# A change to a kernel

A Trainium2 kernel in raw Bass. Each change is traced through the code before it is run; then its result is given, and at the end why.

## The inputs

From the reference program:

~~~python
D_MODEL = 2048
BATCH = 1
SEQ = 256
DEPTH = 1
CHUNK = 64
Q_BLOCK = 128
D_MIX = D_MODEL
A_HEADS = 8
A_DK = 64
A_DV = 2 * A_DK
A_WIDTH = A_HEADS * A_DV
B_HEADS = 4
B_WIDTH = D_MIX - A_WIDTH
B_DV = B_WIDTH // B_HEADS
B_DK = B_DV // 2
GATE_RANK = 16
GATE_TAU = 16.0
N_BUCKETS = 32
MAX_DISTANCE = 256
N_GROUPS = 4
EXPERTS_PER_GROUP = 8
N_EXPERTS = N_GROUPS * EXPERTS_PER_GROUP
TOP_K = 2
D_EXPERT = D_MODEL // 4
MOE_BLOCK = 128
EPS = 1e-6
NEG_INF = -1e30
SZ_QA = A_HEADS * 2 * A_DK
SZ_KA = A_HEADS * 2 * A_DK
SZ_VA = A_WIDTH
SZ_QB = B_HEADS * B_DK
SZ_KB = B_HEADS * B_DK
SZ_VB = B_WIDTH
SZ_RB = B_WIDTH
SZ_ZB = GATE_RANK
D_IN = SZ_QA + SZ_KA + SZ_VA + SZ_QB + SZ_KB + SZ_VB + SZ_RB + SZ_ZB
kernel_name = "hybrid_diffattn_gla_hmoe_block"
_drawn_inputs = setup_inputs
def setup_inputs(seed: int = 0) -> dict:
    key = jax.random.key(seed)
    ks = jax.random.split(key, 26)
    f32 = jnp.float32
    nrm = lambda k, shape, s: jax.random.normal(k, shape, f32) * s
    gain = lambda k, shape: 1.0 + 0.05 * jax.random.normal(k, shape, f32)
    D, L = D_MODEL, DEPTH
    return {
        "x": nrm(ks[0], (BATCH, SEQ, D), 1.0),
        "c": nrm(ks[1], (BATCH, D), 1.0),
        "rel_bias": nrm(ks[2], (N_BUCKETS, A_HEADS), 0.5),
        "w_ada": nrm(ks[3], (L, D, 6 * D), 0.5 * D ** -0.5),
        "b_ada": nrm(ks[4], (L, 6 * D), 0.02),
        "g_pre_mix": gain(ks[5], (L, D)),
        "g_post_mix": gain(ks[6], (L, D)),
        "w_in": nrm(ks[7], (L, D, D_IN), D ** -0.5),
        "w_alpha": nrm(ks[8], (L, GATE_RANK, B_HEADS * B_DK), GATE_RANK ** -0.5),
        "b_alpha": nrm(ks[9], (L, B_HEADS * B_DK), 0.1),
        "lam_q1": nrm(ks[10], (L, A_DK), 0.1),
        "lam_k1": nrm(ks[11], (L, A_DK), 0.1),
        "lam_q2": nrm(ks[12], (L, A_DK), 0.1),
        "lam_k2": nrm(ks[13], (L, A_DK), 0.1),
        "g_sub_a": gain(ks[14], (L, A_DV)),
        "g_norm_b": gain(ks[15], (L, B_DV)),
        "w_out": nrm(ks[16], (L, D_MIX, D), D_MIX ** -0.5),
        "g_pre_ffn": gain(ks[17], (L, D)),
        "g_post_ffn": gain(ks[18], (L, D)),
        "w_router_g": nrm(ks[19], (L, D, N_GROUPS), D ** -0.5),
        "b_router_g": nrm(ks[20], (L, N_GROUPS), 0.01),
        "w_router_e": nrm(ks[21], (L, D, N_EXPERTS), D ** -0.5),
        "b_router_e": nrm(ks[22], (L, N_EXPERTS), 0.01),
        "w1": nrm(ks[23], (L, N_EXPERTS, D, D_EXPERT), D ** -0.5),
        "w3": nrm(ks[24], (L, N_EXPERTS, D, D_EXPERT), D ** -0.5),
        "w2": nrm(ks[25], (L, N_EXPERTS, D_EXPERT, D), D_EXPERT ** -0.5),
    }
def setup_inputs(seed=0):
    import zlib
    import numpy as np
    out = dict(_drawn_inputs(seed))
    spreads = {}
    factors = {'lam_q1': 4.51, 'g_post_ffn': 3.868, 'b_router_g': 8.0, 'b_router_e': 3.975}
    for name, (base, spread) in spreads.items():
        noise = np.random.default_rng([zlib.crc32(name.encode()), seed]).standard_normal(out[name].shape)
        drawn = base * np.exp(spread * noise) if base else spread * noise
        out[name] = __import__('jax').numpy.asarray(drawn.astype(out[name].dtype))
    for name, factor in factors.items():
        out[name] = (out[name] * factor).astype(out[name].dtype)
    return out
~~~

## The kernel

This version passes the check below. Parts that the changes do not touch are left out, as marked.

~~~python
import math
from contextlib import ExitStack
import numpy as np
import concourse.bass as bass
from concourse import mybir
D = 2048
S = 256
P = 128
TT = S // P
KD = D // P
CHUNK = 64
A_HEADS, A_DK, A_DV = 8, 64, 128
B_HEADS, B_DK, B_DV = 4, 128, 256
GATE_RANK, GATE_TAU = 16, 16.0
N_BUCKETS, MAX_DISTANCE = 32, 256
N_GROUPS, PER_GROUP = 4, 8
NE = N_GROUPS * PER_GROUP
F = D // 4
D_IN = 3 * 1024 + 2 * 512 + 2 * 1024 + GATE_RANK
EPS = 1e-6
LAM_INIT = 0.8 - 0.6 * math.exp(-0.3 * 0)
NEG = -1e30
ROWS = 32
MAX_TILES = NE + (2 * S - NE) // ROWS + 1
UNIT = 8192
REL = 2 * S - 1
SKEW = 384
C_ID, C_LT, C_SUF, C_ONE, C_IOTA, C_THR, C_TOK, C_NH, C_HALF, C_BKT = 0, 128, 256, 384, 512, 544, 552, 554, 558, 560
C_KEEP = C_BKT
C_ALL = C_BKT + 512
ORDER = [0, 2, 4, 1, 3, 5, 7, 6, 8, 9, 10, 11]
TRANSPOSED = {0, 1, 2, 3, 6}
ATT = 2 * A_HEADS
HEADS_READY = [6, 12]
MODS = [0, 1, 2, 3, 4, 5]
def head_block(i):
    g = i // 4
    return 4 * (g // 2) + i % 4, g % 2
def t5_bucket(rel):
    nb = N_BUCKETS // 2
    exact = nb // 2
    n = np.abs(rel)
    nf = np.maximum(n, 1).astype(np.float32)
    large = exact + (np.log(nf / exact) / math.log(MAX_DISTANCE / exact) * (nb - exact)).astype(np.int32)
    return np.where(rel > 0, nb, 0) + np.where(n < exact, n, np.minimum(large, nb - 1))
# ... lines 46 to 58 left out
    rel = np.arange(REL) - (S - 1)
# ... lines 60 to 87 left out
def build(nc, a, out):
    f32, i32, u32 = mybir.dt.float32, mybir.dt.int32, mybir.dt.uint32
    ALU, ACT, AX = mybir.AluOpType, mybir.ActivationFunctionType, mybir.AxisListType
    SCHED = schedule()
    STREAM = [s for s in SCHED if s[0] in ("ada", "wout") or (s[0] == "proj" and s[2] == 0)]
    SLOT = {s[:3]: (n % 3, n // 3) for n, s in enumerate(STREAM)}
    ctx = ExitStack()
    with ctx:
        def sb(name, shape, dt=f32):
            return ctx.enter_context(nc.sbuf_tensor(name, shape, dt))
        def sem(name):
            return ctx.enter_context(nc.semaphore(name))
        def dram(name, shape, dt=f32):
            return nc.dram_tensor(name, shape, dt, kind="Internal")
        stream = sb("stream", [P, 5, UNIT])
        resid = sb("resid", [P, TT, D])
        acc = sb("acc", [P, D])
        wk = sb("wk", [P, 4096])
        cst = sb("cst", [P, C_KEEP])
        wr = sb("wr", [P, KD, N_GROUPS + NE])
# ... lines 108 to 111 left out
        mod = sb("mod", [P, 6, KD])
        gsub = sb("gsub", [P, 1])
        gnb = sb("gnb", [P, 2])
        lamv = sb("lamv", [P, 8])
        st = sb("st", [P, 96])
        cums = sb("cums", [1, NE + 1], i32)
        slots = sb("slots", [P, 2 * TT], u32)
        pairs = sb("pairs", [P, 2 * TT, 2], i32)
        idx = sb("idx", [ROWS, 2], i32)
        gate = sb("gate", [P, 2])
        ident = cst[:, C_ID:C_ID + P]
        ones = cst[:, C_ONE:C_ONE + P]
        def view(t, lo, n, c):
            return t[:, lo:lo + n * c].rearrange("p (n c) -> p n c", n=n)
# ... lines 126 to 140 left out
        wzb = view(s3, 7168, KD, GATE_RANK)
        relb, relrow, lamw = wk[0:N_BUCKETS, 3584:3592], wk[0:A_HEADS, 3600:3984], wk[:, 0:256]
        g1b = wk[:, 0:D]
        xg, xe = wk[0:ROWS, 0:D], view(wk, 2048, KD, ROWS)
        ab, eh, hid, ye = wk[:, 2560:2816], view(wk, 2816, 2, 64), view(wk, 2944, 2, 64), wk[:, 3072:3584]
        RSHAPES = dict(L=(TT, 36), g8=(TT, 8), gm=(TT, 8), gi=(TT, 8), ng=(TT, 1), gf=(TT, 1), sel=(TT, 4), eg=(TT, 4, 8), es=(TT, 8),
                       em=(TT, 8), ei=(TT, 8), d2=(TT, 1), ef=(TT, 2), ex=(TT, 2), oh=(TT, 2, NE), M=(TT, NE), w=(TT, 2), e2=(TT, 1),
                       gs=(TT, 1), ge=(TT, 4), cnt=(NE,), cmp=(NE, 8), nt=(NE,), zero=(NE,), cum=(NE,), base=(NE,), pos=(TT, NE), sf=(TT, 2))
        def R(name):
            lo = sum(int(np.prod(v)) for k, v in RSHAPES.items() if list(RSHAPES).index(k) < list(RSHAPES).index(name))
            shape = RSHAPES[name]
            v = s3[:, lo:lo + int(np.prod(shape))]
            if name in ("gi", "ei"):
                v = v.bitcast(u32)
            if len(shape) == 2:
                v = v.rearrange("p (a b) -> p a b", a=shape[0])
            if len(shape) == 3:
                v = v.rearrange("p (a b c) -> p a b c", a=shape[0], b=shape[1])
            return v
        def fin_rows(j):
            return stream[:, 0, D * j:D * j + D]
        ps = ctx.enter_context(nc.psum_tensor("ps", [P, 8, 512], f32))
        def bank(b, *dims):
            if not dims:
                return ps[:, b, :]
            return ps[:, b, 0:dims[0] * dims[1]].rearrange("p (n c) -> p n c", n=dims[0])
        skew = dram("skew", [A_HEADS, P, SKEW])
        gdram = dram("gdram", [2, P, KD])
        h2d = dram("h2d", [S, D])
        slot_tab = dram("slot_tab", [MAX_TILES, ROWS, 2], i32)
        ys = dram("ys", [MAX_TILES * ROWS, D])
        c_in, const_in, x_in, par_in, late_in = sem("c_in"), sem("const_in"), sem("x_in"), sem("par_in"), sem("late_in")
        bias_in, skew_out = sem("bias_in"), sem("skew_out")
        unit_in = [sem(f"unit_in{i}") for i in range(3)]
        ada_done = sem("ada_done")
        act_c, dve_c, pool_c = sem("act_chain"), sem("dve_chain"), sem("pool_chain")
        relrow_ps, relrow_sb, masked = sem("relrow_ps"), sem("relrow_sb"), sem("masked")
        c_exp, ye_zero, ys_zero = sem("c_exp"), sem("ye_zero"), sem("ys_zero")
        xsq, xr, xn = sem("xsq"), sem("xr"), sem("xn")
        xT_ps, xT_sb = sem("xT_ps"), sem("xT_sb")
        mod_ps, mod_sb = sem("mod_ps"), sem("mod_sb")
# ... lines 182 to 190 left out
        rb_exp, rb_sb, gla_sq, gla_rs, gla_sb = sem("rb_exp"), sem("rb_sb"), sem("gla_sq"), sem("gla_rs"), sem("gla_sb")
        glaT_ps, glaT_sb = sem("glaT_ps"), sem("glaT_sb")
        g_sb, g1_out, g2_out, g1_in, g2_in, xre_in = sem("g_sb"), sem("g1_out"), sem("g2_out"), sem("g1_in"), sem("g2_in"), sem("xre_in")
        y_tot, y_sum, y_rs, x1_sb, x1_sq, x1_rs, h2_sb, h2_out = sem("y_tot"), sem("y_sum"), sem("y_rs"), sem("x1_sb"), sem("x1_sq"), sem("x1_rs"), sem("h2_sb"), sem("h2_out")
        h2T_ps, h2T_dve, h2T_act = sem("h2T_ps"), sem("h2T_dve"), sem("h2T_act")
        log_ps, g_max, r_exp1, e_max, r_exp2, m_sb, rank_ps, route_sb, tab_out, tab_zero = (
            sem("log_ps"), sem("g_max"), sem("r_exp1"), sem("e_max"), sem("r_exp2"), sem("m_sb"), sem("rank_ps"),
            sem("route_sb"), sem("tab_out"), sem("tab_zero"))
        w1_in, w3_in, w2_in = [sem("w1_in0"), sem("w1_in1")], [sem("w3_in0"), sem("w3_in1")], sem("w2_in")
        idx_in, xg_in, gate_in = sem("idx_in"), sem("xg_in"), sem("gate_in")
        xe_ps, xe_t, xe_sb, ab_ps, ab_sb, h_ps, h_exp, h_t, hid_sb, ye_ps, ye_sb, ye_out = (
            sem("xe_ps"), sem("xe_t"), sem("xe_sb"), sem("ab_ps"), sem("ab_sb"), sem("h_ps"), sem("h_exp"), sem("h_t"),
            sem("hid_sb"), sem("ye_ps"), sem("ye_sb"), sem("ye_out"))
        fin_in, fin_sum, fin_sq, fin_rs, fin_sb, fin_out = (
            [sem("fin_in0"), sem("fin_in1")], sem("fin_sum"), sem("fin_sq"), sem("fin_rs"), sem("fin_sb"), sem("fin_out"))
        w_ada = a["w_ada"].rearrange("l (p k) (m n) -> (l p) k m n", p=P, m=6)
        w_in = a["w_in"].rearrange("l (p k) n -> (l p) k n", p=P)
        w_out = a["w_out"].rearrange("l (k p) n -> (l p) k n", p=P)
# ... lines 209 to 212 left out
        out_d = out.rearrange("b (t p) d -> (b p) t d", p=P)
        def row_bcast(ap, n):
            return bass.AP(tensor=ap.tensor, offset=ap.offset, ap=[[0, P], [1, n]])
        def DECAY(n, h):
            return 32 + 8 * (n // 2) + 2 * h + n % 2
        def vec(ap):
            return ap.rearrange("l (p k) -> (l p) k", p=P)
# ... lines 220 to 237 left out
        def w_unit(e, t):
            return t[bass.ds(e, 1)].rearrange("e p n -> (e p) n")
        block = ctx.enter_context(nc.Block())
        @block.sync
        def _(sp):
            def wait_used(item):
                if item[0] == "ada":
                    sp.wait_ge(ada_done, 4 * MODS.index(item[1]) + item[2] + 1)
                elif item[0] == "proj":
                    sp.wait_ge(proj_ps, 2 * item[1] + 2)
                else:
                    sp.wait_ge(proj_ps, 24 + 2 * item[1] + 2)
            for n, item in enumerate(STREAM):
                s = n % 3
                if n >= 3:
                    wait_used(STREAM[n - 3])
                dst = stream[:, s, :]
                if item[0] == "ada":
                    _, m, q = item
                    sp.dma_start(dst.rearrange("p (k n) -> p k n", k=4), w_ada[:, 4 * q:4 * q + 4, m, :]).then_inc(unit_in[s], 16)
                elif item[0] == "proj":
                    c = ORDER[item[1]]
                    sp.dma_start(dst.rearrange("p (k n) -> p k n", k=KD), w_in[:, :, 512 * c:512 * c + 512]).then_inc(unit_in[s], 16)
                else:
                    u = item[1]
                    sp.dma_start(dst.rearrange("p (k n) -> p k n", k=KD), w_out[:, :, 512 * u:512 * u + 512]).then_inc(unit_in[s], 16)
            for n in range(len(STREAM) - 3, len(STREAM)):
                wait_used(STREAM[n])
                if n % 3 == 0:
                    sp.dma_start(W1[0], w1[0]).then_inc(w1_in[0], 16)
                elif n % 3 == 1:
                    sp.dma_start(W1[1], w1[1]).then_inc(w1_in[1], 16)
                else:
                    sp.dma_start(W3[0], w3[0]).then_inc(w3_in[0], 16)
            sp.wait_ge(proj_ps, 24 + 8)
            sp.dma_start(W2.rearrange("p (k n) -> p k n", k=4), w2[0]).then_inc(w2_in, 16)
            sp.wait_ge(route_sb, 1)
            sp.dma_start(W3[1], w3[1]).then_inc(w3_in[1], 16)
            done = sp.value_load(cums[0:1, 1:2], min_val=1, max_val=MAX_TILES)
            sp.wait_ge(ye_ps, done)
            sp.dma_start(W2.rearrange("p (k n) -> p k n", k=4), w2[1]).then_inc(w2_in, 16)
            with sp.Fori(1, NE // 2) as i:
                for b in range(2):
                    e = 2 * i + b
                    done = sp.value_load(cums[0:1, bass.ds(e - 1, 1)], min_val=1, max_val=MAX_TILES)
                    sp.wait_ge(ye_ps, done)
                    sp.dma_start(W1[b], w_unit(e, w1)).then_inc(w1_in[b], 16)
                    sp.dma_start(W3[b], w_unit(e, w3)).then_inc(w3_in[b], 16)
                    done = sp.value_load(cums[0:1, bass.ds(e, 1)], min_val=1, max_val=MAX_TILES)
                    sp.wait_ge(ye_ps, done)
                    sp.dma_start(W2.rearrange("p (k n) -> p k n", k=4),
                                 w2[bass.ds(e, 1)].rearrange("e p k n -> (e p) k n")).then_inc(w2_in, 16)
        @block.tensor
        def _(pe):
            pe.wait_ge(const_in, 32)
            pe.wait_ge(par_in, 16 * len(params))
# ... lines 294 to 444 left out
            nc.tensor.matmul(rk[:, 1, :], lt, R("M")[:, 1, :], start=False, stop=True)
            nc.tensor.matmul(rk[:, 2, :], ones, R("M")[:, 0, :], start=True, stop=False)
            nc.tensor.matmul(rk[:, 2, :], ones, R("M")[:, 1, :], start=False, stop=True).then_inc(rank_ps, 1)
            pe.wait_ge(route_sb, 1)
            with pe.Fori(0, NE // 2) as i:
                for b in range(2):
                    lo = pe.value_load(cums[0:1, bass.ds(2 * i + b, 1)], min_val=0, max_val=MAX_TILES)
                    hi = pe.value_load(cums[0:1, bass.ds(2 * i + b + 1, 1)], min_val=1, max_val=MAX_TILES)
# ... lines 453 to 455 left out
                    a13 = [W1[b].rearrange("p (k f) -> p k f", k=KD), W3[b].rearrange("p (k f) -> p k f", k=KD)]
                    w2v = W2.rearrange("p (k n) -> p k n", k=4)
                    with pe.Fori(lo, hi) as t:
                        pe.wait_ge(xg_in, 16 * t + 16)
                        pe.nop(nofuse=True)
                        for k in range(KD):
                            last = nc.tensor.transpose(bank(0, KD, ROWS)[:, k, :], xg[:, k::KD], ident[0:ROWS, 0:ROWS])
                        last.then_inc(xe_ps, 1)
                        pe.wait_ge(xe_sb, t + 1)
                        for k in range(KD):
                            for g in range(4):
                                last = nc.tensor.matmul(bank(1)[32 * g:32 * g + 32, 0:256], xe[:, k, :], a13[g // 2][:, k, 256 * (g % 2):256 * (g % 2) + 256],
                                                        start=(k == 0), stop=(k == KD - 1))
                        last.then_inc(ab_ps, 1)
                        pe.wait_ge(ab_sb, t + 1)
                        for c in range(2):
                            last = nc.tensor.transpose(bank(2, 2, P)[:, c, :], ab[:, P * c:P * c + P], ident)
                        last.then_inc(h_ps, 1)
                        pe.wait_ge(hid_sb, t + 1)
                        pe.wait_ge(w2_in, 32 * i + 16 * b + 16)
                        for k in range(4):
                            for g in range(4):
                                last = nc.tensor.matmul(bank(3)[32 * g:32 * g + 32, :], hid[:, k % 2, 32 * (k // 2):32 * (k // 2) + 32], w2v[:, k, 512 * g:512 * g + 512],
                                                        start=(k == 0), stop=(k == 3))
                        last.then_inc(ye_ps, 1)
        @block.vector
        def _(dve):
            n_c = [0]
            def step(ins):
                ins.then_inc(dve_c, 1)
                n_c[0] += 1
            def settle():
                dve.wait_ge(dve_c, n_c[0])
            def link(ins):
                step(ins)
                settle()
            V = nc.vector
# ... lines 493 to 638 left out
                        ins = V.tensor_scalar(h2T[:, 4 * j + k, P * t:P * t + P], bank(2 + j, 4, P)[:, k, :], mod[:, 4, 4 * j + k:4 * j + k + 1],
                                              mod[:, 3, 4 * j + k:4 * j + k + 1], ALU.mult, ALU.add)
                    ins.then_inc(h2T_dve, 1)
            dve.wait_ge(log_ps, 1)
            dve.wait_ge(h2_out, 32)
            L, g8 = R("L"), R("g8")
            link(V.memset(g8, -3.0e38))
            link(V.tensor_tensor(L, bank(0, TT, 36), br[:, :].unsqueeze(1).to_broadcast((P, TT, 36)), ALU.add))
# ... lines 647 to 665 left out
                    link(V.tensor_scalar(R("oh")[:, t, j, :], cst[:, C_IOTA:C_IOTA + NE], R("ex")[:, t, j:j + 1], None, ALU.is_equal))
# ... lines 667 to 677 left out
            link(V.tensor_copy(R("cnt"), rk[:, 2, :]))
            link(V.tensor_tensor(R("cmp"), R("cnt").unsqueeze(2).to_broadcast((P, NE, 8)),
                                 cst[:, C_THR:C_THR + 8].unsqueeze(1).to_broadcast((P, NE, 8)), ALU.is_gt))
            link(V.tensor_reduce(R("nt"), R("cmp"), axis=AX.X, op=ALU.add))
            link(V.tensor_scalar(R("nt"), R("nt"), 1.0, None, ALU.max))
            link(V.memset(R("zero"), 0.0))
            link(V.tensor_tensor_scan(R("cum"), R("nt"), R("zero"), 0.0, ALU.add, ALU.add))
            link(V.memset(cums[0:1, 0:1], 0))
            link(V.tensor_copy(cums[0:1, 1:NE + 1], R("cum")[0:1, :]))
            link(V.tensor_tensor(R("base"), R("cum"), R("nt"), ALU.subtract))
            for t in range(TT):
                link(V.scalar_tensor_tensor(out=R("pos")[:, t, :], in0=R("base"), scalar=float(ROWS), in1=rk[:, t, :], op0=ALU.mult, op1=ALU.add))
                for j in range(2):
                    link(V.tensor_tensor(R("oh")[:, t, j, :], R("oh")[:, t, j, :], R("pos")[:, t, :], ALU.mult))
            link(V.tensor_reduce(R("sf"), R("oh"), axis=AX.X, op=ALU.add))
            dve.wait_ge(tab_zero, 16 * (ROWS // 2))
            link(V.tensor_copy(slots[:, :], R("sf").rearrange("p t j -> p (t j)")))
            for t in range(TT):
                for j in range(2):
                    link(V.tensor_copy(pairs[:, 2 * t + j, 0:1], cst[:, C_TOK + t:C_TOK + t + 1]))
                    ins = V.tensor_copy(pairs[:, 2 * t + j, 1:2].bitcast(f32), R("w")[:, t, j:j + 1])
                    if (t, j) != (TT - 1, 1):
                        link(ins)
            ins.then_inc(route_sb, 1)
            dve.wait_ge(route_sb, 1)
            total = dve.value_load(cums[0:1, NE:NE + 1], min_val=NE, max_val=MAX_TILES)
            with dve.Fori(0, total) as t:
                dve.wait_ge(xe_ps, t + 1)
                V.tensor_tensor(xe, bank(0, KD, ROWS), mod[:, 4, :].unsqueeze(2).to_broadcast((P, KD, ROWS)), ALU.mult).then_inc(xe_t, 1)
                dve.wait_ge(xe_t, t + 1)
                V.tensor_tensor(xe, xe, mod[:, 3, :].unsqueeze(2).to_broadcast((P, KD, ROWS)), ALU.add).then_inc(xe_sb, 1)
                dve.wait_ge(h_exp, t + 1)
                hp = bank(2, 2, P)
                V.tensor_scalar_add(eh, eh, 1.0).then_inc(h_t, 1)
# ... lines 712 to 714 left out
                V.tensor_tensor(eh, hp[:, :, 0:64], eh, ALU.mult).then_inc(h_t, 1)
                dve.wait_ge(h_t, 3 * t + 3)
                V.tensor_tensor(hid, hp[:, :, 64:128], eh, ALU.mult).then_inc(hid_sb, 1)
                dve.wait_ge(ye_ps, t + 1)
                dve.wait_ge(gate_in, 64 * t + 64)
                V.tensor_scalar(ye, bank(3), gate[:, 1:2], None, ALU.mult).then_inc(ye_sb, 1)
            dve.wait_ge(g2_in, 16)
            for t in range(TT):
                dve.wait_ge(fin_in[t], 32)
                ga, gb = fin_rows(2 * t), fin_rows(2 * t + 1)
                V.tensor_tensor(ga, ga, gb, ALU.add).then_inc(fin_sum, 1)
            for t in range(TT):
                dve.wait_ge(fin_rs, t + 1)
                link(V.scalar_tensor_tensor(out=fin_rows(2 * t), in0=fin_rows(2 * t), scalar=st[:, 70 + t:71 + t], in1=acc[:, :], op0=ALU.mult, op1=ALU.mult))
                V.tensor_tensor(resid[:, t, :], resid[:, t, :], fin_rows(2 * t), ALU.add).then_inc(fin_sb, 1)
        @block.scalar
        def _(act):
            n_c = [0]
            def link(ins):
                ins.then_inc(act_c, 1)
                n_c[0] += 1
                act.wait_ge(act_c, n_c[0])
            A = nc.scalar.activation
# ... lines 738 to 851 left out
                        act.dma_start(resid[:, :, :], x_d).then_inc(xre_in, 16)
                        act.wait_ge(g1_out, 16)
                        act.dma_start(g1b, row_bcast(gdram[0, :, :], D)).then_inc(g1_in, 16)
            act.wait_ge(g2_out, 16)
            act.dma_start(acc[:, :], row_bcast(gdram[1, :, :], D)).then_inc(g2_in, 16)
            for t in range(TT):
                act.wait_ge(x1_sb, t + 1)
                A(h2T[:, 0:8, :], resid[:, t, :].rearrange("p (k n) -> p k n", k=8), ACT.Square, accum_out=st[:, 60 + t:61 + t]).then_inc(x1_sq, 1)
                act.wait_ge(x1_sq, t + 1)
            for t in range(TT):
                act.wait_ge(h2_sb, t + 1)
                act.dma_start(h2d[P * t:P * t + P, :], y[:, t, :]).then_inc(h2_out, 16)
            for t in range(TT):
                for j in (1, 3):
                    act.wait_ge(h2T_ps, 4 * t + j + 1)
# ... lines 867 to 873 left out
            act.wait_ge(e_max, 1)
            A(R("e2"), R("d2"), ACT.Exp).then_inc(r_exp2, 1)
            act.wait_ge(route_sb, 1)
            act.wait_ge(ys_zero, 16)
            act.wait_ge(tab_out, 64)
            total = act.value_load(cums[0:1, NE:NE + 1], min_val=NE, max_val=MAX_TILES)
            with act.Fori(0, total) as t:
                gsrc = slot_tab[bass.ds(t, 1), :, :].rearrange("t r c -> (t r) c").bitcast(f32)
                for g in range(4):
                    act.dma_start(gate[32 * g:32 * g + 32, :], gsrc).then_inc(gate_in, 16)
                act.wait_ge(ab_ps, t + 1)
                A(ab, bank(1)[:, 0:256], ACT.Copy).then_inc(ab_sb, 1)
                act.wait_ge(h_ps, t + 1)
                A(eh, bank(2, 2, P)[:, :, 0:64], ACT.Exp, scale=-1.0).then_inc(h_exp, 1)
                act.wait_ge(ye_sb, t + 1)
                for g in range(4):
                    act.dma_start(ys[bass.ds(t * ROWS, ROWS), 512 * g:512 * g + 512], ye[32 * g:32 * g + 32, :]).then_inc(ye_out, 16)
                act.wait_ge(ye_out, 64 * t + 64)
            for t in range(TT):
                act.wait_ge(fin_sum, t + 1)
                A(fin_rows(2 * t + 1), fin_rows(2 * t), ACT.Square, accum_out=st[:, 66 + t:67 + t]).then_inc(fin_sq, 1)
            for t in range(TT):
                act.wait_ge(fin_sb, t + 1)
                act.dma_start(out_d[:, t, :], resid[:, t, :]).then_inc(fin_out, 16)
            act.wait_ge(fin_out, 32)
        @block.gpsimd
        def _(pool):
            n_c = [0]
            def rms(src, dst, width):
                n = src.shape[1]
                nc.gpsimd.tensor_scalar(dst, src, 1.0 / width, EPS, ALU.mult, ALU.add).then_inc(pool_c, 1)
                n_c[0] += 1
                pool.wait_ge(pool_c, n_c[0])
                return nc.gpsimd.tensor_tensor(dst, dst, cst[:, C_NH:C_NH + n], ALU.pow)
            for dst, src in params:
                pool.dma_start(dst, src).then_inc(par_in, 16)
            pool.memset(slots[0:MAX_TILES, :], 0).then_inc(pool_c, 1)
            n_c[0] += 1
            pool.wait_ge(pool_c, n_c[0])
            for r in range(ROWS // 2):
                pool.dma_start(slot_tab[:, 2 * r:2 * r + 2, :].rearrange("t a b -> t (a b)"), slots[0:MAX_TILES, :].bitcast(i32)).then_inc(tab_zero, 16)
            pool.wait_ge(const_in, 32)
            for t in range(TT):
                pool.wait_ge(xsq, t + 1)
# ... lines 918 to 936 left out
                    pool.wait_ge(gla_sq, t + 1)
                    rms(st[:, 24:28], st[:, 28:32], B_DV).then_inc(gla_rs, 1)
            pool.wait_ge(oT_sb, 4)
            pool.memset(ye, 0.0).then_inc(ye_zero, 1)
            pool.wait_ge(ye_zero, 1)
            pool.dma_start(ys[NE * ROWS:MAX_TILES * ROWS, :].rearrange("(p r) (g n) -> p (r g) n", p=P, g=4),
                           ye.unsqueeze(1).to_broadcast((P, 4 * (MAX_TILES - NE) * ROWS // P, 512))).then_inc(ys_zero, 16)
            pool.wait_ge(y_tot, 1)
            rms(st[:, 56:58], st[:, 58:60], D).then_inc(y_rs, 1)
            for t in range(TT):
                pool.wait_ge(x1_sq, t + 1)
                rms(st[:, 60 + t:61 + t], st[:, 62 + t:63 + t], D).then_inc(x1_rs, 1)
            pool.wait_ge(route_sb, 1)
            pool.wait_ge(tab_zero, 16 * (ROWS // 2))
            tab_rows = slot_tab[:, :, :].rearrange("t r c -> (t r) c")
            for j in range(2 * TT):
                pool.indirect_dma_start(tab_rows, bass.IndirectOffsetOnAxis(ap=slots[:, j:j + 1], axis=0), pairs[:, j, :], None).then_inc(tab_out, 16)
            pool.wait_ge(tab_out, 64)
            pool.wait_ge(h2_out, 32)
            total = pool.value_load(cums[0:1, NE:NE + 1], min_val=NE, max_val=MAX_TILES)
            def gather():
                pool.indirect_dma_start(xg, None, h2d[:, :], bass.IndirectOffsetOnAxis(ap=idx[:, 0:1].bitcast(u32), axis=0)).then_inc(xg_in, 16)
            pool.dma_start(idx[:, :], slot_tab[0, :, :]).then_inc(idx_in, 16)
            pool.wait_ge(idx_in, 16)
            gather()
            with pool.Fori(1, total) as t:
                pool.wait_ge(xe_ps, t)
                pool.wait_ge(xg_in, 16 * t)
                pool.dma_start(idx[:, :], slot_tab[bass.ds(t, 1), :, :].rearrange("t r c -> (t r) c")).then_inc(idx_in, 16)
                pool.wait_ge(idx_in, 16 * t + 16)
                pool.nop(nofuse=True)
                gather()
            pool.wait_ge(ye_out, total * 64)
            pool.nop(nofuse=True)
            for j in range(2 * TT):
                pool.indirect_dma_start(fin_rows(j), None, ys[:, :], bass.IndirectOffsetOnAxis(ap=slots[:, j:j + 1], axis=0)).then_inc(fin_in[j // 2], 16)
            for t in range(TT):
                pool.wait_ge(fin_sq, t + 1)
                rms(st[:, 66 + t:67 + t], st[:, 70 + t:71 + t], D).then_inc(fin_rs, 1)
NAMES = ["x", "c", "rel_bias", "w_ada", "b_ada", "g_pre_mix", "g_post_mix", "w_in", "w_alpha", "b_alpha", "lam_q1", "lam_k1",
         "lam_q2", "lam_k2", "g_sub_a", "g_norm_b", "w_out", "g_pre_ffn", "g_post_ffn", "w_router_g", "b_router_g",
         "w_router_e", "b_router_e", "w1", "w3", "w2"]
def kernel(**inputs):
# ... lines 980 to 984 left out
    aps = {n[3:]: nc.dram_tensor(n, v.shape, mybir.dt.from_np(v.dtype), kind="ExternalInput").ap() for n, v in arrays.items()}
    out = nc.dram_tensor("out", (1, S, D), mybir.dt.float32, kind="ExternalOutput").ap()
# ... lines 987 to 989 left out
~~~

## The check

Each version is built for the chip and then run in the instruction-level simulator with its race detector on. The run must end, and the outputs must be finite and agree with the reference within bounds. A version can fail by a data race, a semaphore race, a deadlock, NaN or inf, wrong values, a read of memory that it has not written, or a refusal by the build. The simulator fills memory that was never written with NaN and refuses most reads of bytes that still belong to an earlier tile.

## Change 1, to the kernel above

~~~diff
--- before.py
+++ after.py
@@ -115,10 +115,8 @@
         lamv = sb("lamv", [P, 8])
         st = sb("st", [P, 96])
         cums = sb("cums", [1, NE + 1], i32)
-        slots = sb("slots", [P, 2 * TT], u32)
-        pairs = sb("pairs", [P, 2 * TT, 2], i32)
-        idx = sb("idx", [ROWS, 2], i32)
-        gate = sb("gate", [P, 2])
+        rel = sb("rel", [P, TT, 2])
+        gates = sb("gates", [P, TT, 2])
         ident = cst[:, C_ID:C_ID + P]
         ones = cst[:, C_ONE:C_ONE + P]
         def view(t, lo, n, c):
@@ -141,11 +139,17 @@
         wzb = view(s3, 7168, KD, GATE_RANK)
         relb, relrow, lamw = wk[0:N_BUCKETS, 3584:3592], wk[0:A_HEADS, 3600:3984], wk[:, 0:256]
         g1b = wk[:, 0:D]
-        xg, xe = wk[0:ROWS, 0:D], view(wk, 2048, KD, ROWS)
+        xe = view(wk, 2048, KD, ROWS)
         ab, eh, hid, ye = wk[:, 2560:2816], view(wk, 2816, 2, 64), view(wk, 2944, 2, 64), wk[:, 3072:3584]
+        pg, pgT = view(wk, 3584, TT, P), view(wk, 3840, TT, P)
+        wrf = wr[:, :, :].rearrange("p k n -> p (k n)")
+        hit, hitg = view(wrf, 0, 2 * TT, ROWS), view(wrf, 128, 2 * TT, ROWS)
+        pick = view(wrf, 256, TT, ROWS)
+        ysum = [acc[:, :], wk[:, 0:D]]
+        x1r, g2b = view(stream[:, 0, :], 0, TT, D), stream[:, 0, 2 * D:3 * D]
         RSHAPES = dict(L=(TT, 36), g8=(TT, 8), gm=(TT, 8), gi=(TT, 8), ng=(TT, 1), gf=(TT, 1), sel=(TT, 4), eg=(TT, 4, 8), es=(TT, 8),
                        em=(TT, 8), ei=(TT, 8), d2=(TT, 1), ef=(TT, 2), ex=(TT, 2), oh=(TT, 2, NE), M=(TT, NE), w=(TT, 2), e2=(TT, 1),
-                       gs=(TT, 1), ge=(TT, 4), cnt=(NE,), cmp=(NE, 8), nt=(NE,), zero=(NE,), cum=(NE,), base=(NE,), pos=(TT, NE), sf=(TT, 2))
+                       gs=(TT, 1), ge=(TT, 4), cnt=(NE,), cmp=(NE, 8), nt=(NE,), zero=(NE,), cum=(NE,), base=(NE,), pos=(TT, NE))
         def R(name):
             lo = sum(int(np.prod(v)) for k, v in RSHAPES.items() if list(RSHAPES).index(k) < list(RSHAPES).index(name))
             shape = RSHAPES[name]
@@ -157,8 +161,6 @@
             if len(shape) == 3:
                 v = v.rearrange("p (a b c) -> p a b c", a=shape[0], b=shape[1])
             return v
-        def fin_rows(j):
-            return stream[:, 0, D * j:D * j + D]
         ps = ctx.enter_context(nc.psum_tensor("ps", [P, 8, 512], f32))
         def bank(b, *dims):
             if not dims:
@@ -166,16 +168,14 @@
             return ps[:, b, 0:dims[0] * dims[1]].rearrange("p (n c) -> p n c", n=dims[0])
         skew = dram("skew", [A_HEADS, P, SKEW])
         gdram = dram("gdram", [2, P, KD])
-        h2d = dram("h2d", [S, D])
-        slot_tab = dram("slot_tab", [MAX_TILES, ROWS, 2], i32)
-        ys = dram("ys", [MAX_TILES * ROWS, D])
+        x1d = dram("x1d", [P, TT, D])
         c_in, const_in, x_in, par_in, late_in = sem("c_in"), sem("const_in"), sem("x_in"), sem("par_in"), sem("late_in")
         bias_in, skew_out = sem("bias_in"), sem("skew_out")
         unit_in = [sem(f"unit_in{i}") for i in range(3)]
         ada_done = sem("ada_done")
         act_c, dve_c, pool_c = sem("act_chain"), sem("dve_chain"), sem("pool_chain")
         relrow_ps, relrow_sb, masked = sem("relrow_ps"), sem("relrow_sb"), sem("masked")
-        c_exp, ye_zero, ys_zero = sem("c_exp"), sem("ye_zero"), sem("ys_zero")
+        c_exp = sem("c_exp")
         xsq, xr, xn = sem("xsq"), sem("xr"), sem("xn")
         xT_ps, xT_sb = sem("xT_ps"), sem("xT_sb")
         mod_ps, mod_sb = sem("mod_ps"), sem("mod_sb")
@@ -191,18 +191,19 @@
         rb_exp, rb_sb, gla_sq, gla_rs, gla_sb = sem("rb_exp"), sem("rb_sb"), sem("gla_sq"), sem("gla_rs"), sem("gla_sb")
         glaT_ps, glaT_sb = sem("glaT_ps"), sem("glaT_sb")
         g_sb, g1_out, g2_out, g1_in, g2_in, xre_in = sem("g_sb"), sem("g1_out"), sem("g2_out"), sem("g1_in"), sem("g2_in"), sem("xre_in")
-        y_tot, y_sum, y_rs, x1_sb, x1_sq, x1_rs, h2_sb, h2_out = sem("y_tot"), sem("y_sum"), sem("y_rs"), sem("x1_sb"), sem("x1_sq"), sem("x1_rs"), sem("h2_sb"), sem("h2_out")
+        y_tot, y_sum, y_rs, x1_sb, x1_sq, x1_rs, h2_sb, x1_out = sem("y_tot"), sem("y_sum"), sem("y_rs"), sem("x1_sb"), sem("x1_sq"), sem("x1_rs"), sem("h2_sb"), sem("x1_out")
         h2T_ps, h2T_dve, h2T_act = sem("h2T_ps"), sem("h2T_dve"), sem("h2T_act")
-        log_ps, g_max, r_exp1, e_max, r_exp2, m_sb, rank_ps, route_sb, tab_out, tab_zero = (
+        pick_sb, pick_c, pg_sb, pgT_ps, pgT_sb, spread_ps, ysum_sb, ysum_zero = (
+            sem("pick_sb"), sem("pick_c"), sem("pg_sb"), sem("pgT_ps"), sem("pgT_sb"), sem("spread_ps"), sem("ysum_sb"), sem("ysum_zero"))
+        log_ps, g_max, r_exp1, e_max, r_exp2, m_sb, rank_ps, route_sb = (
             sem("log_ps"), sem("g_max"), sem("r_exp1"), sem("e_max"), sem("r_exp2"), sem("m_sb"), sem("rank_ps"),
-            sem("route_sb"), sem("tab_out"), sem("tab_zero"))
+            sem("route_sb"))
         w1_in, w3_in, w2_in = [sem("w1_in0"), sem("w1_in1")], [sem("w3_in0"), sem("w3_in1")], sem("w2_in")
-        idx_in, xg_in, gate_in = sem("idx_in"), sem("xg_in"), sem("gate_in")
-        xe_ps, xe_t, xe_sb, ab_ps, ab_sb, h_ps, h_exp, h_t, hid_sb, ye_ps, ye_sb, ye_out = (
+        xe_ps, xe_t, xe_sb, ab_ps, ab_sb, h_ps, h_exp, h_t, hid_sb, ye_ps, ye_sb = (
             sem("xe_ps"), sem("xe_t"), sem("xe_sb"), sem("ab_ps"), sem("ab_sb"), sem("h_ps"), sem("h_exp"), sem("h_t"),
-            sem("hid_sb"), sem("ye_ps"), sem("ye_sb"), sem("ye_out"))
-        fin_in, fin_sum, fin_sq, fin_rs, fin_sb, fin_out = (
-            [sem("fin_in0"), sem("fin_in1")], sem("fin_sum"), sem("fin_sq"), sem("fin_rs"), sem("fin_sb"), sem("fin_out"))
+            sem("hid_sb"), sem("ye_ps"), sem("ye_sb"))
+        fin_in, fin_sq, fin_rs, fin_sb, fin_out = (
+            sem("fin_in"), sem("fin_sq"), sem("fin_rs"), sem("fin_sb"), sem("fin_out"))
         w_ada = a["w_ada"].rearrange("l (p k) (m n) -> (l p) k m n", p=P, m=6)
         w_in = a["w_in"].rearrange("l (p k) n -> (l p) k n", p=P)
         w_out = a["w_out"].rearrange("l (k p) n -> (l p) k n", p=P)
@@ -271,6 +272,7 @@
                     sp.dma_start(W3[0], w3[0]).then_inc(w3_in[0], 16)
             sp.wait_ge(proj_ps, 24 + 8)
             sp.dma_start(W2.rearrange("p (k n) -> p k n", k=4), w2[0]).then_inc(w2_in, 16)
+            sp.wait_ge(g2_out, 16)
             sp.wait_ge(route_sb, 1)
             sp.dma_start(W3[1], w3[1]).then_inc(w3_in[1], 16)
             done = sp.value_load(cums[0:1, 1:2], min_val=1, max_val=MAX_TILES)
@@ -287,6 +289,10 @@
                     sp.wait_ge(ye_ps, done)
                     sp.dma_start(W2.rearrange("p (k n) -> p k n", k=4),
                                  w2[bass.ds(e, 1)].rearrange("e p k n -> (e p) k n")).then_inc(w2_in, 16)
+            done = sp.value_load(cums[0:1, NE - 1:NE], min_val=1, max_val=MAX_TILES)
+            sp.wait_ge(ye_ps, done)
+            sp.dma_start(x1r, x1d[:, :, :]).then_inc(fin_in, 16)
+            sp.dma_start(g2b, row_bcast(gdram[1, :, :], D)).then_inc(fin_in, 16)
         @block.tensor
         def _(pe):
             pe.wait_ge(const_in, 32)
@@ -445,7 +451,20 @@
             nc.tensor.matmul(rk[:, 1, :], lt, R("M")[:, 1, :], start=False, stop=True)
             nc.tensor.matmul(rk[:, 2, :], ones, R("M")[:, 0, :], start=True, stop=False)
             nc.tensor.matmul(rk[:, 2, :], ones, R("M")[:, 1, :], start=False, stop=True).then_inc(rank_ps, 1)
+            def pick_rows():
+                for k in range(KD):
+                    for t2 in range(TT):
+                        last = nc.tensor.matmul(bank(0, KD, ROWS)[:, k, :], resid[:, t2, k::KD], pick[:, t2, :], start=(t2 == 0), stop=(t2 == TT - 1))
+                last.then_inc(xe_ps, 1)
+            def spread(t2):
+                for g in range(4):
+                    r = slice(32 * g, 32 * g + 32)
+                    last = nc.tensor.matmul(bank(4 + g), pgT[r, t2, :], ye[r, :], start=True, stop=True)
+                last.then_inc(spread_ps, 1)
             pe.wait_ge(route_sb, 1)
+            pe.wait_ge(pick_sb, 1)
+            pick_rows()
+            pe.wait_ge(ysum_zero, TT)
             with pe.Fori(0, NE // 2) as i:
                 for b in range(2):
                     lo = pe.value_load(cums[0:1, bass.ds(2 * i + b, 1)], min_val=0, max_val=MAX_TILES)
@@ -456,21 +475,27 @@
                     a13 = [W1[b].rearrange("p (k f) -> p k f", k=KD), W3[b].rearrange("p (k f) -> p k f", k=KD)]
                     w2v = W2.rearrange("p (k n) -> p k n", k=4)
                     with pe.Fori(lo, hi) as t:
-                        pe.wait_ge(xg_in, 16 * t + 16)
-                        pe.nop(nofuse=True)
-                        for k in range(KD):
-                            last = nc.tensor.transpose(bank(0, KD, ROWS)[:, k, :], xg[:, k::KD], ident[0:ROWS, 0:ROWS])
-                        last.then_inc(xe_ps, 1)
                         pe.wait_ge(xe_sb, t + 1)
+                        pe.wait_ge(pgT_sb, t + 1)
                         for k in range(KD):
                             for g in range(4):
                                 last = nc.tensor.matmul(bank(1)[32 * g:32 * g + 32, 0:256], xe[:, k, :], a13[g // 2][:, k, 256 * (g % 2):256 * (g % 2) + 256],
                                                         start=(k == 0), stop=(k == KD - 1))
                         last.then_inc(ab_ps, 1)
+                        pe.wait_ge(ye_sb, t + 1)
+                        spread(0)
                         pe.wait_ge(ab_sb, t + 1)
                         for c in range(2):
                             last = nc.tensor.transpose(bank(2, 2, P)[:, c, :], ab[:, P * c:P * c + P], ident)
                         last.then_inc(h_ps, 1)
+                        pe.wait_ge(ysum_sb, 2 * t + 1)
+                        spread(1)
+                        pe.wait_ge(pg_sb, t + 1)
+                        for t2 in range(TT):
+                            last = nc.tensor.transpose(bank(1)[:, 256 + P * t2:256 + P * t2 + P], pg[:, t2, :], ident)
+                        last.then_inc(pgT_ps, 1)
+                        pe.wait_ge(pick_sb, t + 2)
+                        pick_rows()
                         pe.wait_ge(hid_sb, t + 1)
                         pe.wait_ge(w2_in, 32 * i + 16 * b + 16)
                         for k in range(4):
@@ -478,6 +503,12 @@
                                 last = nc.tensor.matmul(bank(3)[32 * g:32 * g + 32, :], hid[:, k % 2, 32 * (k // 2):32 * (k // 2) + 32], w2v[:, k, 512 * g:512 * g + 512],
                                                         start=(k == 0), stop=(k == 3))
                         last.then_inc(ye_ps, 1)
+            total = pe.value_load(cums[0:1, NE:NE + 1], min_val=NE, max_val=MAX_TILES)
+            pe.wait_ge(ye_sb, total + 1)
+            pe.wait_ge(pgT_sb, total + 1)
+            spread(0)
+            pe.wait_ge(ysum_sb, 2 * total + 1)
+            spread(1)
         @block.vector
         def _(dve):
             n_c = [0]
@@ -639,8 +670,10 @@
                         ins = V.tensor_scalar(h2T[:, 4 * j + k, P * t:P * t + P], bank(2 + j, 4, P)[:, k, :], mod[:, 4, 4 * j + k:4 * j + k + 1],
                                               mod[:, 3, 4 * j + k:4 * j + k + 1], ALU.mult, ALU.add)
                     ins.then_inc(h2T_dve, 1)
+            dve.wait_ge(x1_out, 16)
+            dve.wait_ge(h2_sb, TT)
+            link(V.tensor_copy(resid[:, :, :], y))
             dve.wait_ge(log_ps, 1)
-            dve.wait_ge(h2_out, 32)
             L, g8 = R("L"), R("g8")
             link(V.memset(g8, -3.0e38))
             link(V.tensor_tensor(L, bank(0, TT, 36), br[:, :].unsqueeze(1).to_broadcast((P, TT, 36)), ALU.add))
@@ -689,23 +722,35 @@
                 link(V.scalar_tensor_tensor(out=R("pos")[:, t, :], in0=R("base"), scalar=float(ROWS), in1=rk[:, t, :], op0=ALU.mult, op1=ALU.add))
                 for j in range(2):
                     link(V.tensor_tensor(R("oh")[:, t, j, :], R("oh")[:, t, j, :], R("pos")[:, t, :], ALU.mult))
-            link(V.tensor_reduce(R("sf"), R("oh"), axis=AX.X, op=ALU.add))
-            dve.wait_ge(tab_zero, 16 * (ROWS // 2))
-            link(V.tensor_copy(slots[:, :], R("sf").rearrange("p t j -> p (t j)")))
-            for t in range(TT):
-                for j in range(2):
-                    link(V.tensor_copy(pairs[:, 2 * t + j, 0:1], cst[:, C_TOK + t:C_TOK + t + 1]))
-                    ins = V.tensor_copy(pairs[:, 2 * t + j, 1:2].bitcast(f32), R("w")[:, t, j:j + 1])
-                    if (t, j) != (TT - 1, 1):
-                        link(ins)
-            ins.then_inc(route_sb, 1)
+            link(V.tensor_reduce(rel[:, :, :], R("oh"), axis=AX.X, op=ALU.add))
+            V.tensor_copy(gates[:, :, :], R("w")).then_inc(route_sb, 1)
             dve.wait_ge(route_sb, 1)
             total = dve.value_load(cums[0:1, NE:NE + 1], min_val=NE, max_val=MAX_TILES)
+            iota = cst[:, C_IOTA:C_IOTA + ROWS].unsqueeze(1).to_broadcast((P, 2 * TT, ROWS))
+            rel4 = rel[:, :, :].rearrange("p t j -> p (t j)").unsqueeze(2).to_broadcast((P, 2 * TT, ROWS))
+            gates4 = gates[:, :, :].rearrange("p t j -> p (t j)").unsqueeze(2).to_broadcast((P, 2 * TT, ROWS))
+            def spread_norm():
+                return (V.tensor_tensor(xe, bank(0, KD, ROWS), mod[:, 4, :].unsqueeze(2).to_broadcast((P, KD, ROWS)), ALU.mult),
+                        lambda: V.tensor_tensor(xe, xe, mod[:, 3, :].unsqueeze(2).to_broadcast((P, KD, ROWS)), ALU.add))
+            link(V.tensor_tensor(hit, iota, rel4, ALU.is_equal))
+            V.tensor_tensor(pick, hit[:, 0::2, :], hit[:, 1::2, :], ALU.add).then_inc(pick_sb, 1)
+            dve.wait_ge(xe_ps, 1)
+            first, second = spread_norm()
+            first.then_inc(xe_t, 1)
+            dve.wait_ge(xe_t, 1)
+            second().then_inc(xe_sb, 1)
             with dve.Fori(0, total) as t:
-                dve.wait_ge(xe_ps, t + 1)
-                V.tensor_tensor(xe, bank(0, KD, ROWS), mod[:, 4, :].unsqueeze(2).to_broadcast((P, KD, ROWS)), ALU.mult).then_inc(xe_t, 1)
-                dve.wait_ge(xe_t, t + 1)
-                V.tensor_tensor(xe, xe, mod[:, 3, :].unsqueeze(2).to_broadcast((P, KD, ROWS)), ALU.add).then_inc(xe_sb, 1)
+                V.tensor_tensor(hitg, hit, gates4, ALU.mult).then_inc(pick_c, 1)
+                dve.wait_ge(pick_c, 3 * t + 1)
+                V.tensor_tensor(pg.rearrange("p t (g r) -> p t g r", g=4), hitg[:, 0::2, :].unsqueeze(2).to_broadcast((P, TT, 4, ROWS)),
+                                hitg[:, 1::2, :].unsqueeze(2).to_broadcast((P, TT, 4, ROWS)), ALU.add).then_inc(pg_sb, 1)
+                V.tensor_scalar_add(rel[:, :, :], rel[:, :, :], -float(ROWS)).then_inc(pick_c, 1)
+                dve.wait_ge(pick_c, 3 * t + 2)
+                V.tensor_tensor(hit, iota, rel4, ALU.is_equal).then_inc(pick_c, 1)
+                dve.wait_ge(pick_c, 3 * t + 3)
+                V.tensor_tensor(pick, hit[:, 0::2, :], hit[:, 1::2, :], ALU.add).then_inc(pick_sb, 1)
+                dve.wait_ge(spread_ps, 2 * t + 1)
+                V.tensor_tensor(ysum[0].rearrange("p (g n) -> p g n", g=4), ps[:, 4:8, :], ysum[0].rearrange("p (g n) -> p g n", g=4), ALU.add).then_inc(ysum_sb, 1)
                 dve.wait_ge(h_exp, t + 1)
                 hp = bank(2, 2, P)
                 V.tensor_scalar_add(eh, eh, 1.0).then_inc(h_t, 1)
@@ -715,18 +760,21 @@
                 V.tensor_tensor(eh, hp[:, :, 0:64], eh, ALU.mult).then_inc(h_t, 1)
                 dve.wait_ge(h_t, 3 * t + 3)
                 V.tensor_tensor(hid, hp[:, :, 64:128], eh, ALU.mult).then_inc(hid_sb, 1)
-                dve.wait_ge(ye_ps, t + 1)
-                dve.wait_ge(gate_in, 64 * t + 64)
-                V.tensor_scalar(ye, bank(3), gate[:, 1:2], None, ALU.mult).then_inc(ye_sb, 1)
-            dve.wait_ge(g2_in, 16)
-            for t in range(TT):
-                dve.wait_ge(fin_in[t], 32)
-                ga, gb = fin_rows(2 * t), fin_rows(2 * t + 1)
-                V.tensor_tensor(ga, ga, gb, ALU.add).then_inc(fin_sum, 1)
+                dve.wait_ge(spread_ps, 2 * t + 2)
+                V.tensor_tensor(ysum[1].rearrange("p (g n) -> p g n", g=4), ps[:, 4:8, :], ysum[1].rearrange("p (g n) -> p g n", g=4), ALU.add).then_inc(ysum_sb, 1)
+                dve.wait_ge(xe_ps, t + 2)
+                first, second = spread_norm()
+                first.then_inc(xe_t, 1)
+                dve.wait_ge(xe_t, t + 2)
+                second().then_inc(xe_sb, 1)
+            for h in range(TT):
+                dve.wait_ge(spread_ps, 2 * total + 1 + h)
+                V.tensor_tensor(ysum[h].rearrange("p (g n) -> p g n", g=4), ps[:, 4:8, :], ysum[h].rearrange("p (g n) -> p g n", g=4), ALU.add).then_inc(ysum_sb, 1)
+            dve.wait_ge(fin_in, 32)
             for t in range(TT):
                 dve.wait_ge(fin_rs, t + 1)
-                link(V.scalar_tensor_tensor(out=fin_rows(2 * t), in0=fin_rows(2 * t), scalar=st[:, 70 + t:71 + t], in1=acc[:, :], op0=ALU.mult, op1=ALU.mult))
-                V.tensor_tensor(resid[:, t, :], resid[:, t, :], fin_rows(2 * t), ALU.add).then_inc(fin_sb, 1)
+                link(V.scalar_tensor_tensor(out=ysum[t], in0=ysum[t], scalar=st[:, 70 + t:71 + t], in1=g2b, op0=ALU.mult, op1=ALU.mult))
+                V.tensor_tensor(x1r[:, t, :], x1r[:, t, :], ysum[t], ALU.add).then_inc(fin_sb, 1)
         @block.scalar
         def _(act):
             n_c = [0]
@@ -852,15 +900,11 @@
                         act.dma_start(resid[:, :, :], x_d).then_inc(xre_in, 16)
                         act.wait_ge(g1_out, 16)
                         act.dma_start(g1b, row_bcast(gdram[0, :, :], D)).then_inc(g1_in, 16)
-            act.wait_ge(g2_out, 16)
-            act.dma_start(acc[:, :], row_bcast(gdram[1, :, :], D)).then_inc(g2_in, 16)
             for t in range(TT):
                 act.wait_ge(x1_sb, t + 1)
                 A(h2T[:, 0:8, :], resid[:, t, :].rearrange("p (k n) -> p k n", k=8), ACT.Square, accum_out=st[:, 60 + t:61 + t]).then_inc(x1_sq, 1)
                 act.wait_ge(x1_sq, t + 1)
-            for t in range(TT):
-                act.wait_ge(h2_sb, t + 1)
-                act.dma_start(h2d[P * t:P * t + P, :], y[:, t, :]).then_inc(h2_out, 16)
+            act.dma_start(x1d[:, :, :], resid[:, :, :]).then_inc(x1_out, 16)
             for t in range(TT):
                 for j in (1, 3):
                     act.wait_ge(h2T_ps, 4 * t + j + 1)
@@ -874,27 +918,22 @@
             act.wait_ge(e_max, 1)
             A(R("e2"), R("d2"), ACT.Exp).then_inc(r_exp2, 1)
             act.wait_ge(route_sb, 1)
-            act.wait_ge(ys_zero, 16)
-            act.wait_ge(tab_out, 64)
             total = act.value_load(cums[0:1, NE:NE + 1], min_val=NE, max_val=MAX_TILES)
             with act.Fori(0, total) as t:
-                gsrc = slot_tab[bass.ds(t, 1), :, :].rearrange("t r c -> (t r) c").bitcast(f32)
-                for g in range(4):
-                    act.dma_start(gate[32 * g:32 * g + 32, :], gsrc).then_inc(gate_in, 16)
                 act.wait_ge(ab_ps, t + 1)
                 A(ab, bank(1)[:, 0:256], ACT.Copy).then_inc(ab_sb, 1)
                 act.wait_ge(h_ps, t + 1)
                 A(eh, bank(2, 2, P)[:, :, 0:64], ACT.Exp, scale=-1.0).then_inc(h_exp, 1)
-                act.wait_ge(ye_sb, t + 1)
-                for g in range(4):
-                    act.dma_start(ys[bass.ds(t * ROWS, ROWS), 512 * g:512 * g + 512], ye[32 * g:32 * g + 32, :]).then_inc(ye_out, 16)
-                act.wait_ge(ye_out, 64 * t + 64)
-            for t in range(TT):
-                act.wait_ge(fin_sum, t + 1)
-                A(fin_rows(2 * t + 1), fin_rows(2 * t), ACT.Square, accum_out=st[:, 66 + t:67 + t]).then_inc(fin_sq, 1)
+                act.wait_ge(pgT_ps, t + 1)
+                A(pgT, bank(1)[:, 256:512].rearrange("p (t n) -> p t n", t=TT), ACT.Copy).then_inc(pgT_sb, 1)
+                act.wait_ge(ye_ps, t + 1)
+                A(ye, bank(3), ACT.Copy).then_inc(ye_sb, 1)
+            for t in range(TT):
+                act.wait_ge(ysum_sb, 2 * total + 1 + t)
+                A(stream[:, 1, D * t:D * t + D], ysum[t], ACT.Square, accum_out=st[:, 66 + t:67 + t]).then_inc(fin_sq, 1)
             for t in range(TT):
                 act.wait_ge(fin_sb, t + 1)
-                act.dma_start(out_d[:, t, :], resid[:, t, :]).then_inc(fin_out, 16)
+                act.dma_start(out_d[:, t, :], x1r[:, t, :]).then_inc(fin_out, 16)
             act.wait_ge(fin_out, 32)
         @block.gpsimd
         def _(pool):
@@ -907,11 +946,6 @@
                 return nc.gpsimd.tensor_tensor(dst, dst, cst[:, C_NH:C_NH + n], ALU.pow)
             for dst, src in params:
                 pool.dma_start(dst, src).then_inc(par_in, 16)
-            pool.memset(slots[0:MAX_TILES, :], 0).then_inc(pool_c, 1)
-            n_c[0] += 1
-            pool.wait_ge(pool_c, n_c[0])
-            for r in range(ROWS // 2):
-                pool.dma_start(slot_tab[:, 2 * r:2 * r + 2, :].rearrange("t a b -> t (a b)"), slots[0:MAX_TILES, :].bitcast(i32)).then_inc(tab_zero, 16)
             pool.wait_ge(const_in, 32)
             for t in range(TT):
                 pool.wait_ge(xsq, t + 1)
@@ -937,39 +971,17 @@
                     pool.wait_ge(gla_sq, t + 1)
                     rms(st[:, 24:28], st[:, 28:32], B_DV).then_inc(gla_rs, 1)
             pool.wait_ge(oT_sb, 4)
-            pool.memset(ye, 0.0).then_inc(ye_zero, 1)
-            pool.wait_ge(ye_zero, 1)
-            pool.dma_start(ys[NE * ROWS:MAX_TILES * ROWS, :].rearrange("(p r) (g n) -> p (r g) n", p=P, g=4),
-                           ye.unsqueeze(1).to_broadcast((P, 4 * (MAX_TILES - NE) * ROWS // P, 512))).then_inc(ys_zero, 16)
+            pool.memset(ye, 0.0).then_inc(ye_sb, 1)
+            pool.memset(pgT, 0.0).then_inc(pgT_sb, 1)
             pool.wait_ge(y_tot, 1)
             rms(st[:, 56:58], st[:, 58:60], D).then_inc(y_rs, 1)
             for t in range(TT):
                 pool.wait_ge(x1_sq, t + 1)
                 rms(st[:, 60 + t:61 + t], st[:, 62 + t:63 + t], D).then_inc(x1_rs, 1)
-            pool.wait_ge(route_sb, 1)
-            pool.wait_ge(tab_zero, 16 * (ROWS // 2))
-            tab_rows = slot_tab[:, :, :].rearrange("t r c -> (t r) c")
-            for j in range(2 * TT):
-                pool.indirect_dma_start(tab_rows, bass.IndirectOffsetOnAxis(ap=slots[:, j:j + 1], axis=0), pairs[:, j, :], None).then_inc(tab_out, 16)
-            pool.wait_ge(tab_out, 64)
-            pool.wait_ge(h2_out, 32)
-            total = pool.value_load(cums[0:1, NE:NE + 1], min_val=NE, max_val=MAX_TILES)
-            def gather():
-                pool.indirect_dma_start(xg, None, h2d[:, :], bass.IndirectOffsetOnAxis(ap=idx[:, 0:1].bitcast(u32), axis=0)).then_inc(xg_in, 16)
-            pool.dma_start(idx[:, :], slot_tab[0, :, :]).then_inc(idx_in, 16)
-            pool.wait_ge(idx_in, 16)
-            gather()
-            with pool.Fori(1, total) as t:
-                pool.wait_ge(xe_ps, t)
-                pool.wait_ge(xg_in, 16 * t)
-                pool.dma_start(idx[:, :], slot_tab[bass.ds(t, 1), :, :].rearrange("t r c -> (t r) c")).then_inc(idx_in, 16)
-                pool.wait_ge(idx_in, 16 * t + 16)
-                pool.nop(nofuse=True)
-                gather()
-            pool.wait_ge(ye_out, total * 64)
-            pool.nop(nofuse=True)
-            for j in range(2 * TT):
-                pool.indirect_dma_start(fin_rows(j), None, ys[:, :], bass.IndirectOffsetOnAxis(ap=slots[:, j:j + 1], axis=0)).then_inc(fin_in[j // 2], 16)
+            pool.wait_ge(x1_sb, TT)
+            pool.wait_ge(g2_out, 16)
+            for t in range(TT):
+                pool.memset(ysum[t], 0.0).then_inc(ysum_zero, 1)
             for t in range(TT):
                 pool.wait_ge(fin_sq, t + 1)
                 rms(st[:, 66 + t:67 + t], st[:, 70 + t:71 + t], D).then_inc(fin_rs, 1)
~~~

### Trace

1. Hunks in order.
- SBUF names: `slots`, `pairs`, `idx`, `gate` go; `rel` and `gates` [P,2,2] arrive.
- Views: `xg` goes; `pg` = wk 3584:3840, `pgT` = wk 3840:4096; `hit`, `hitg`, `pick` lie over `wr` columns 0:320; `ysum` = `acc` and wk 0:2048; `x1r`, `g2b` lie in stream slot 0.
- DRAM and semaphores: `x1d` replaces `h2d`, `slot_tab`, `ys`; new `pick_sb`, `pick_c`, `pg_sb`, `pgT_ps`, `pgT_sb`, `spread_ps`, `ysum_sb`, `ysum_zero`, `x1_out`.
- SP: a `g2_out` wait, then loads of `x1r` and `g2b` at the end.
- PE: `pick_rows` (bank 0), `spread` (banks 4 to 7), transposes into bank 1 columns 256:512, and a tail after the loop.
- DVE: `resid` receives `y`; one-hot building; two accumulations into `ysum` per tile; a tail.
- ACT: `x1d` store, copies to `pgT` and `ye`, squares into stream slot 1.
- Pool: zeroes `ye`, `pgT`, `ysum`; all indirect DMAs go.

2. New views. `wr` has 16*36 = 576 columns; `hit` takes 0:128, `hitg` 128:256, `pick` 256:320. Could PE still read router weights there? DVE passes `dve.wait_ge(log_ps, 1)` before writing `hit`, so the logit matmuls are done. The rest of the `wk` and its early users is partly in left-out lines; the printed users (`relb`, `relrow`, `lamw`, `g1b`, `xg`) are early or removed.

3. `resid` overwritten. `link(V.tensor_copy(resid[:, :, :], y))` follows `x1_out` 16 and `h2_sb` 2. The store to `x1d` is issued after both `x1_sb` waits and both squares; its full count is 16. The copy is linked, and `pick_sb` comes later on DVE, so PE reads `resid` after it lands. The routing scratch writes that follow also come after that completed copy.

4. Routing outputs. `rel` and `gates` are written before `route_sb`; `rel` through `link`, `gates` by the incrementing instruction itself. SP loads `W3[1]` after `route_sb`, and no `R(...)` is read afterwards in the printed lines.

5. Shared semaphores `ye_sb` and `pgT_sb`. Can Pool's first increment be confused with ACT's? At t=0 PE waits `pgT_sb` 1 and `ye_sb` 1 before anything that leads to `pgT_ps` or `ye_ps`. ACT can increment only after those, so Pool's increment is always first. At the last tile the values reach total+1. No semaphore race.

6. Deadlock, trip t=0. The prologue gives `pick_sb`=1, `xe_ps`=1, `xe_sb`=1. PE: ab matmuls, `spread(0)` gives `spread_ps`=1, h transposes, then it waits `ysum_sb` 1. DVE meanwhile gives `pg_sb`=1 and `pick_sb`=2, passes `spread_ps` 1, gives `ysum_sb`=1. PE: `spread(1)`, `spread_ps`=2, `pgT_ps`=1, `pick_rows` gives `xe_ps`=2, then it waits `hid_sb`. DVE passes `h_exp` 1, gives `hid_sb`=1, passes `spread_ps` 2, gives `ysum_sb`=2, passes `xe_ps` 2, gives `xe_sb`=2. ACT gives `pgT_sb`=2, then `ye_sb`=2 after `ye_ps` 1. Trip t=1 finds every count it needs; trip t shifts each by one (or by 2 or 3 for `ysum_sb`, `spread_ps`, `pick_c`, `h_t`). No cycle.

7. DVE chain inside the loop. `pick_c` goes 3t+1 (hitg), 3t+2 (rel), 3t+3 (hit), each waited before its reader. `pg` is rewritten in trip t+1 only after `xe_ps` t+2, which PE raises behind the `pg` transposes. `pick` is rewritten after the previous `xe_ps`. These close.

8. Operands. `spread` takes `pgT[r, t2, :]` and `ye[r, :]`, both from partition 32g, K=32, M=128, N=512. The Trainium skill's TensorE page allows row starts 0/32/64/96. Each row tile writes its own bank 4+g, so the PSUM rule against two row tiles in one bank is kept. DVE's accumulation has one PSUM input and one SBUF input.

9. Banks 0 to 3. Bank 0: DVE's read ends before `xe_sb` t+1, which PE waits before the next `pick_rows`. Bank 1: columns 0:256 are read by ACT before `ab_sb` t+1, which PE waits before the transposes; columns 256:512 are read before `pgT_sb` t+2, waited in the next trip. Bank 2: the next writing follows `hid_sb`. Bank 3: ACT's copy ends before `ye_sb` t+2, and the next ye matmuls follow that wait. `pick_rows` closes each k group before opening the next, so clearing bits in the bank does no harm.

10. Banks 4 to 7 inside the loop. `spread(1)` overwrites what DVE reads for `ysum[0]`; PE waits `ysum_sb` 2t+1 first. `spread(0)` of trip t+1 overwrites what DVE reads for `ysum[1]` in trip t. Which wait orders that? PE starts trip t+1 with `pe.wait_ge(xe_sb, t + 2)` in effect. DVE issues the `xe` writes after the `ysum[1]` add; the DVE queue is strict FIFO, and the next op does not start until the pipe empties. So the in-loop case is ordered through `xe_sb`.

11. Banks 4 to 7 after the loop. The tail is:
`pe.wait_ge(ye_sb, total + 1)`
`pe.wait_ge(pgT_sb, total + 1)`
`spread(0)`
The wait on `xe_sb` that protected the in-loop case is absent here. Is there another path from DVE's last `ysum[1]` read? In trip T = total-1, DVE does: `hid_sb` reaches total; then `dve.wait_ge(spread_ps, 2 * t + 2)`; then the add reading `ps[:, 4:8, :]`, raising `ysum_sb` to 2*total.
PE's last waits on DVE in that trip are `ysum_sb` 2T+1, `pg_sb`, `pick_sb` T+2 and `hid_sb` total, all raised by instructions before that add.
`ye_sb` total+1 comes from ACT behind `ye_ps` total, and `pgT_sb` total+1 from ACT behind `pgT_ps` total. Before raising these two counts, ACT waits on no DVE event after the add.

12. With numbers, total = 40. After `hid_sb`=40, PE runs the ye matmuls, ACT copies bank 3, and PE may write banks 4 to 7 in the tail. In parallel DVE reads 2048 fp32 per partition from those banks to raise `ysum_sb` to 80. PE next waits on `ysum_sb` at 81, only after the tail `spread(0)`. Nothing orders the write behind the read, in any run.
Left-out PE lines 453-455 stand before the tile loop of each expert, so they cannot order the tail after the last tile. The PSUM page adds that a TensorE write and a VectorE read in one bank and quadrant at once is a collision error.

13. Remaining places. `x1r` lands in slot 0 after `ye_ps` reaches `cums[31]`, so expert 30 has finished with `W1[0]`; slot 1 is scratch only after `ysum_sb` 2*total+1. `g2b` is covered by `g2_out`, and `x1d` by `route_sb` behind DVE's `x1_out` wait. `fin_in` 32 requires both loads in full. `ysum` is zeroed before PE's first `spread`, which DVE waits for.

14. Weighing. The loop counts, the zeroed first contribution and the late loads hold. The single fault is the tail: `spread(0)` after the loop overwrites banks 4 to 7 while DVE's last `ysum[1]` accumulation is ordered by no wait. It exists on every schedule, and nothing earlier is expected to fail. The forecast is a PSUM data race between TensorE and VectorE.

Verdict before the run: it fails with a data race (chance of passing: 6 in 100).

### Result

The version failed with a data race.

~~~text
PsumBankConflict: PSUM bank conflict (core 0): PE WRITE(ps) and the earlier DVE READ(ps) both use PSUM bank 4, partitions 0-31, and nothing orders them: the earlier instruction is DVE instruction #819 and engine PE is only synchronized with DVE instructions through #818.
Prior Instruction I-2656 : DVE TensorTensor wait:S[spread_ps]>=R[DVE_tmp_2653] out=[dt.float32@wk_set:[[4096, 128], [1, 2048]]] in=[dt.float32@ps_set+2048:[[4096, 128], [1, 2048]], dt.float32@wk_set:[[4096, 128], [1, 2048]]] op=AluOpType.add  update:S[ysum_sb]++1
Current Instruction I-1867 :  PE Matmult wait:S[pgT_sb]>=R[PE_tmp_1863] out=[dt.float32@ps_set+2048:[[4096, 128], [1, 512]]] in=[dt.float32@wk_set+3072:[[4096, 32], [1, 512]], dt.float32@wk_set+3840:[[4096, 32], [1, 128]]] start_tensor_calc=True stop_tensor_calc=True tile_size=(32, 128) tile_position=(0, 0) 
~~~

## Trying a fix

Steps 11 and 12 found this fault. DVE #819 is the last `ysum[1]` add; #818 produces `hid`. PE's Matmult waiting on `pgT_sb` opens the tail `spread(0)`. The repair takes that add's own count: `ysum_sb` at `2 * total`, before bank 4 is overwritten.

~~~diff
--- before.py
+++ after.py
@@ -507,4 +507,5 @@
             pe.wait_ge(ye_sb, total + 1)
             pe.wait_ge(pgT_sb, total + 1)
+            pe.wait_ge(ysum_sb, 2 * total)
             spread(0)
             pe.wait_ge(ysum_sb, 2 * total + 1)
~~~

Each trip raises `ysum_sb` twice, so `2 * total` comes only with the last loop add, and banks 4 to 7 are then free. That add needs `spread_ps` at `2 * total`, already raised by the last in-loop `spread(1)`, so no cycle forms. Increments `2 * total + 1` and later follow the tail matmuls. In the loop `xe_sb` already orders the reuse. The remaining risk is a fault in the final norm or in the values, not reached so far. Chance of passing: 90 in 100.

The patched version passed the check.

The patched version passes, which confirms the missing wait and the check meets no further fault behind it; it was not run on a chip. The patch cures the fault: the tail's `spread(0)` now starts behind DVE's last loop add. It gives up only the overlap of that add with the tail's `spread(0)`, which was the race itself. No other printed place needs the same wait.

## Why change 1 failed

The rule that decides the case is the PSUM page's: accesses by two engines to one bank and quadrant have to be ordered. Before the change there was no such tail: PE's work ended with the loop, and the tiles were combined from `ys` behind `pool.wait_ge(ye_out, total * 64)`.

On a chip, an overlap raises `PSUM_COLLISION` and gives wrong reads, and an early write loses the contribution. Whether the two overlap there is not run.

The trace in hindsight. Step 11 decided it and step 12 put it in numbers.

Step 10 is false in "the next op does not start until the pipe empties": the VectorE page adds that a next op that is not held starts earlier. The in-loop ordering still stands on DVE's strict FIFO and the `xe_t` and `xe_sb` waits, and the patched version leaves those lines unchanged.

Step 13's claim that slot 0 is `W1[0]` rests on a left-out definition.

To carry over. When a loop's work on a reused buffer is finished in a tail after the loop, check that the tail's first write to each buffer is ordered behind the last trip's read of it, by a wait of its own or through another; a wait at the top of the loop body does not carry over to the tail.
